# A change to a kernel

A Trainium2 kernel in raw Bass. Each change is traced through the code before it is run; then its result is given, and at the end why.

## The inputs

From the reference program:

~~~python
D_MODEL = 1024
BATCH = 1
SEQ = 256
DEPTH = 1
DEC_BATCH = 8
DEC_SEQ = 4
PAST_LEN = 2048
PAGE_SIZE = 128
D_MIX = D_MODEL
D_RET = D_MIX // 2
D_MOBA = D_MIX - D_RET
RET_HEADS = 4
RET_DK = D_RET // RET_HEADS
RET_DV = D_RET // RET_HEADS
RET_CHUNK = 128
MOBA_HEADS = 8
MOBA_HD = D_MOBA // MOBA_HEADS
MOBA_BLOCK = 256
MOBA_TOPK = 3
MOBA_Q_BLOCK = 64
N_EXPERTS = 32
TOP_K = 4
D_FF = D_MODEL
SWIGLU_LIMIT = 7.0
SWIGLU_ALPHA = 1.702
ROPE_BASE = 10000.0
EPS = 1e-5
D_IN = 4 * D_RET + 3 * D_MOBA
SPLIT_POINTS = (D_RET, 2 * D_RET, 3 * D_RET, 4 * D_RET, 4 * D_RET + D_MOBA, 4 * D_RET + 2 * D_MOBA)
NEG = -1e30
kernel_name = 'hymba_retention_moba_moe_step'
_drawn_inputs = setup_inputs
def setup_inputs(seed: int = 0) -> dict:
    key = jax.random.key(seed)
    ks = jax.random.split(key, 18)
    f32 = jnp.float32
    n_pages = PAST_LEN // PAGE_SIZE
    n_used = DEC_BATCH * n_pages
    n_phys = n_used + n_used // 4
    def nrm(k, shape, s):
        return jax.random.normal(k, shape, f32) * s
    return {
        'x_prompt': nrm(ks[0], (BATCH, SEQ, D_MODEL), 1.0),
        'x_sample': nrm(ks[1], (DEC_BATCH, DEC_SEQ, D_MODEL), 1.0),
        'cache_k': nrm(ks[2], (DEPTH, n_phys, PAGE_SIZE, MOBA_HEADS, MOBA_HD), 1.0),
        'cache_v': nrm(ks[3], (DEPTH, n_phys, PAGE_SIZE, MOBA_HEADS, MOBA_HD), 1.0),
        'state_ret': nrm(ks[4], (DEPTH, DEC_BATCH, RET_HEADS, RET_DK, RET_DV), 0.3),
        'page_table': jax.random.permutation(ks[5], n_phys)[:n_used].reshape(DEC_BATCH, n_pages).astype(jnp.int32),
        'norm1_g': 1.0 + nrm(ks[6], (DEPTH, D_MODEL), 0.02),
        'w_in': nrm(ks[7], (DEPTH, D_MODEL, D_IN), D_MODEL ** -0.5),
        'ret_norm_g': 1.0 + nrm(ks[8], (DEPTH, D_RET), 0.02),
        'w_out': nrm(ks[9], (DEPTH, D_MIX, D_MODEL), D_MIX ** -0.5),
        'norm2_g': 1.0 + nrm(ks[10], (DEPTH, D_MODEL), 0.02),
        'router_w': nrm(ks[11], (DEPTH, D_MODEL, N_EXPERTS), D_MODEL ** -0.5),
        'router_b': nrm(ks[12], (DEPTH, N_EXPERTS), 0.01),
        'w_gate_up': nrm(ks[13], (DEPTH, N_EXPERTS, D_MODEL, 2 * D_FF), D_MODEL ** -0.5),
        'b_gate_up': nrm(ks[14], (DEPTH, N_EXPERTS, 2 * D_FF), 0.01),
        'w_down': nrm(ks[15], (DEPTH, N_EXPERTS, D_FF, D_MODEL), D_FF ** -0.5),
        'b_down': nrm(ks[16], (DEPTH, N_EXPERTS, D_MODEL), 0.01),
        'final_norm_g': 1.0 + nrm(ks[17], (D_MODEL,), 0.02),
    }
def setup_inputs(seed=0):
    import zlib
    import numpy as np
    out = dict(_drawn_inputs(seed))
    spreads = {}
    factors = {'b_gate_up': 8.0, 'b_down': 8.0, 'final_norm_g': 2.853}
    for name, (base, spread) in spreads.items():
        noise = np.random.default_rng([zlib.crc32(name.encode()), seed]).standard_normal(out[name].shape)
        drawn = base * np.exp(spread * noise) if base else spread * noise
        out[name] = __import__('jax').numpy.asarray(drawn.astype(out[name].dtype))
    for name, factor in factors.items():
        out[name] = (out[name] * factor).astype(out[name].dtype)
    return out
~~~

## The kernel

This version passes the check below. Parts that the changes do not touch are left out, as marked.

~~~python
from contextlib import ExitStack
import numpy as np
import concourse.bass as bass
from concourse import mybir
F32 = mybir.dt.float32
I32 = mybir.dt.int32
U32 = mybir.dt.uint32
ALU = mybir.AluOpType
ACT = mybir.ActivationFunctionType
AXX = mybir.AxisListType.X
P = 128
D = 1024
KC = D // P
LP = 256
NS = 32
SEQS = 8
PAGES = 16
TILES = 3
TOK = LP + NS
COLS = (P, P, NS)
E = 32
F2 = 2048
SLOTS = 64
# ... lines 24 to 33 stand in the diff
RH = 4
MH = 8
SCALE = 64 ** -0.5
# ... lines 37 to 43 left out
def shape_constants():
# ... lines 45 to 49 left out
    put("ident", np.eye(P))
    put("eps", np.full((P, 1), EPS))
    put("lane", np.stack([np.arange(P) % 32, np.arange(P) % 64], 1))
    half = 64
    inv = (np.float32(10000.0) ** (-np.arange(half, dtype=np.float32) / half)).astype(np.float32)
    pos = [np.arange(P), P + np.arange(P), PAGES * P + np.arange(NS) % 4]
    ang = [(p.astype(np.float32)[:, None] * inv[None]).astype(np.float32) for p in pos]
    for name, f in (("cos", np.cos), ("sin", np.sin)):
        t = np.zeros((P, TILES * half), np.float32)
        for n, a in enumerate(ang):
            t[: len(a), n * half:(n + 1) * half] = f(a.astype(np.float64))
# ... lines 61 to 67 left out
    same = seq[:, None] == seq[None, :]
# ... lines 69 to 96 left out
    table, at = {"late": (first_late, 0)}, 0
# ... lines 98 to 104 left out
    def bank(self):
        return self.banks[self.n % 2]
# ... lines 107 to 124 left out
def build_kernel(nc, t, table, outs):
    with ExitStack() as ctx:
# ... lines 127 to 132 left out
        psum = ctx.enter_context(nc.psum_tensor("psum", [P, 8, 512], F32))
        def at(start, *dims):
            flat = arena[:, start:start + int(np.prod(dims))]
            if len(dims) == 1:
                return flat
# ... lines 138 to 145 stand in the diff
        kt_sb = at(DN, 2, 4 * 512)
        x_sb = at(DN + 4096, TILES, D)
# ... lines 148 to 161 left out
        ident = const("ident")
        cur = C0 + ncols
        gain = at(cur, 28); cur += 28
# ... lines 165 to 174 left out
        HT = cur; cur += 2304
        h_t = at(HT, KC, TOK)
        Z = cur; cur += 4608
# ... lines 178 to 183 left out
        SR = cur; cur += 4096
        s_raw = at(SR, 2, PAGES * P)
        Q = cur; cur += 3328
        mq_t = at(Q, 4, TOK)
        mk_t = at(Q + 1152, 4, TOK)
# ... lines 189 to 195 stand in the diff
        turn_1 = at(MX, TILES, RH, 64)
        q_t32 = at(SR, P)
        o_sb = (at(SR + 1024, 512), mv_s)
# ... lines 199 to 211 left out
        v_blk = at(SR, SEQS, P)
        y = at(SR, TILES, D)
        f_gain = at(SR + 3072, D)
        h2_t = at(HT, KC, TOK)
        hn = at(Z, TILES, D)
        out2 = at(Z + 3072, D)
        y_quarters = at(Z + 4096, 256)
        xt = at(HT, KC, P)
# ... lines 220 to 224 left out
        sel = at(MX, TILES, 2, SLOTS)
# ... lines 226 to 230 left out
        squares = at(HT, D)
        y_out = hn
# ... lines 233 to 244 left out
        before = at(Q + 1114, 2, 64)
# ... lines 246 to 256 left out
        iota, earlier, ones = late_const("iota"), late_const("earlier"), late_const("ones")
# ... lines 258 to 271 left out
        BLOCKS = [4, 5, 6, 0, 1, 2, 3]
        SLOT = [0, 1, 2, 0, 1, 2, 0]
        late_in, st2_stored = sem("late_in"), sem("st2_stored")
        consts_in, tables_in, gains_in, pages_in, router_in = map(sem, (
            "consts_in", "tables_in", "gains_in", "pages_in", "router_in"))
# ... lines 277 to 306 left out
        wt_in = [sem(f"wt_in{i}") for i in range(RING)]
        w_used, u_read, esel_ready, hn_copied, quarters_ready = map(sem, (
            "w_used", "u_read", "esel_ready", "hn_copied", "quarters_ready"))
# ... lines 310 to 318 left out
        mark = {}
        block = ctx.enter_context(nc.Block())
        def wait_all(engine, marks):
            for semaphore, value in marks:
                engine.wait_ge(semaphore, value)
# ... lines 324 to 328 left out
        UNITS_IN = (3, 3, 3, 3, 3, 4, 3, 3, 4, 3, 0, 0, 0, 0)
        assert sum(UNITS_IN) == K_UNITS
        @block.tensor
        def _(pe):
            A = Ring((0, 1), a_full, a_empty)
            V = Ring((2, 3), d_full, d_empty)
            mm, tr = nc.tensor.matmul, nc.tensor.transpose
            def transposes(ring, blocks, rows=P):
# ... lines 337 to 339 left out
                for src in blocks:
                    m = src.shape[1]
                    last = tr(psum[0:m, b, col:col + rows], src, ident[0:rows, 0:rows])
                    col += rows
# ... lines 344 to 347 left out
            pe.sem_inc(u_read, 1)
            pe.wait_ge(consts_in, 16)
# ... lines 350 to 357 stand in the diff
                for ring, k0 in ((A, 0), (V, 4)):
                    n = transposes(ring, [x_sb[:, tile, k * P:(k + 1) * P] for k in range(k0, k0 + 4)])
# ... lines 360 to 363 left out
            def sample_part(b):
# ... lines 365 to 367 left out
                for k in range(KC):
                    for j in range(4):
                        last = mm(psum[NS * j:NS * (j + 1), A.bank(), 0:P],
# ... lines 371 to 373 left out
            def k_unit(u):
# ... lines 375 to 382 left out
                for x in range(4):
                    for c in range(4):
                        last = mm(psum[NS * c:NS * (c + 1), bank, P * (n % 4):P * (n % 4 + 1)],
# ... lines 386 to 388 left out
            def prompt_part(b, tile):
                units = UNITS_IN[2 * b + tile]
                first = sum(UNITS_IN[0:2 * b + tile])
# ... lines 392 to 395 left out
                for k in range(KC):
                    last = mm(psum[:, bank, :], h_t[:, k, tile * P:(tile + 1) * P],
# ... lines 398 to 400 left out
                    for u in range(first + units * k // KC, first + units * (k + 1) // KC):
                        k_unit(u)
                return n
            def slot_transposes(slot):
                return [transposes(A, [z[0:COLS[tile], slot, tile, c * P:(c + 1) * P] for c in range(4)],
# ... lines 406 to 424 left out
            for g in range(2):
                for c in range(4):
                    last = mm(psum[NS * c:NS * (c + 1), 5, NS * g:NS * (g + 1)],
# ... lines 428 to 449 left out
            def own_transposes(g):
                pe.wait_ge(own_probs, g + 1)
                V.wait_empty(pe)
                tr(psum[0:NS, V.bank(), 0:P], own_s[:, g, :], ident)
                pe.wait_ge(o_recip, g + 1)
                for s in range(4):
                    last = mm(psum[NS * s:NS * (s + 1), V.bank(), P:P + 1], ident[:, s::4], sm[:, g, 50:51],
                              start=True, stop=True)
                return V.filled(last)
            def values(v, n_pt, n_own=None):
                g, q = v // 4, v % 4
                pe.wait_ge(a_empty, n_pt)
                if q == 0:
# ... lines 463 to 465 left out
                    for s in range(4):
                        mm(psum[NS * s:NS * (s + 1), 6 + g, :], pt_own[0:NS, g, s::4],
                           mv_s[0:NS, :], start=True, stop=False, skip_group_check=True)
                for x in range(2):
                    pe.wait_ge(v_in[x], 64 * (v + 1))
                    for r in range(2):
                        for s in range(4):
                            j = 2 * x + r
                            last = mm(psum[NS * s:NS * (s + 1), 6 + g, :],
                                      pt_sb[:, v % 2, j * P + s:(j + 1) * P:4],
                                      v_raw[:, x, s, 512 * r:512 * (r + 1)], start=False,
                                      stop=q == 3 and j == 3, skip_group_check=True)
# ... lines 478 to 489 left out
            for u in range(6):
                V.wait_empty(pe)
                heads = HEADS0[4 * u:4 * u + 4] if u < 2 else HEADS1[2 * (u - 2):2 * (u - 2) + 2]
                for n, h in enumerate(heads):
                    r = 64 * (h % 2)
                    tile, w = (0, P) if u < 2 else (1, LP)
                    last = mm(psum[:, V.bank(), n * w:(n + 1) * w],
# ... lines 497 to 505 left out
            mark["block6"] = (a_full, A.n)
# ... lines 507 to 516 left out
            for half, ring in ((0, A), (1, V)):
                ring.wait_empty(pe)
                b = ring.bank()
                for c in range(2):
                    for u in range(2):
                        h = 2 * (2 * half + c) + u
# ... lines 523 to 528 left out
                        last = mm(o[:, P:LP], z[:, 2, 1, 64 * h:64 * (h + 1)],
# ... lines 530 to 535 left out
            for src, sample_ring in ((rot_q, A), (rot_k, V)):
                for tile, ring in ((0, A), (1, V), (2, sample_ring)):
                    r = COLS[tile]
                    rt.append((ring, transposes(ring, [src[0:r, tile, c, :] for c in range(4)], r)))
# ... lines 540 to 547 left out
            for tile in range(3):
# ... lines 549 to 551 left out
                for h in range(RH):
                    last = mm(psum[0:w, V.bank(), h * w:(h + 1) * w], rk_t[:, h, lo:lo + w],
# ... lines 554 to 557 left out
            for tile, ring in ((0, A), (1, V)):
                ring.wait_empty(pe)
                for h in range(RH):
                    last = mm(psum[:, ring.bank(), h * P:(h + 1) * P], k_dec[:, tile, h, :],
# ... lines 562 to 572 left out
            def output_part(tile, half, bank, chunks):
                for k in chunks:
                    last = mm(psum[:, bank, :], mix_t[:, k, tile * P:(tile + 1) * P],
                              win[:, (7 + half) % 3, k, :], start=k == 4, stop=k == 3,
                              skip_group_check=True)
                return last
            def output_sample(half):
                A.wait_empty(pe)
                for k in range(KC):
                    for j in range(4):
                        last = mm(psum[NS * j:NS * (j + 1), A.bank(), 0:P], mix_t[:, k, LP:TOK],
                                  win[:, (7 + half) % 3, k, j * P:(j + 1) * P],
                                  start=k == 0, stop=k == KC - 1)
                mark[f"w_out_s{half}"] = (a_empty, A.filled(last))
            def retention_output(tile):
                A.wait_empty(pe)
                for h in range(RH):
                    o = psum[:, A.bank(), h * P:(h + 1) * P]
                    last = mm(o, sc_p[:, tile, h, :], z_rv[:, tile, h * P:(h + 1) * P],
                              start=True, stop=tile == 0, skip_group_check=True)
                    if tile == 1:
                        last = mm(o, qd_t[:, h, :], st1[:, h, :], start=False, stop=True,
                                  skip_group_check=True)
                mark["ret_out"] = (a_empty, A.filled(last))
            def sample_retention_output():
                A.wait_empty(pe)
                o = [psum[NS * h:NS * (h + 1), A.bank(), 0:P] for h in range(RH)]
                for h in range(RH):
                    mm(o[h], sc_s[0:NS, h, :], z_rv[0:NS, 2, h * P:(h + 1) * P],
                       start=True, stop=False, skip_group_check=True)
                for s in range(SEQS):
                    for h in range(RH):
                        last = mm(o[h], qdm_flat[:, h, NS * s:NS * (s + 1)], state[:, s, h, :],
                                  start=False, stop=s == SEQS - 1, skip_group_check=True)
# ... lines 607 to 610 left out
            def sample_state(h):
                pe.wait_ge(vblk_ready, h + 1)
                for half in range(2):
                    V.wait_empty(pe)
                    last = mm(psum[:, V.bank(), :], k_dec[0:NS, 2, h, :],
                              v_blk[0:NS, 4 * half:4 * half + 4, :], start=True, stop=True)
# ... lines 617 to 646 left out
            def logits(tile):
                w = COLS[tile]
                for k in range(KC):
                    last = mm(psum[0:w, LOGITS[tile], E * tile:E * (tile + 1)], h2_t[:, k, tile * P:tile * P + w],
                              rw[:, k, :], start=k == 0, stop=k == KC - 1)
                return last
            def norm_transposes(tile):
                for ring, k0 in ((A, 0), (V, 4)):
                    transposes(ring, [hn[:, tile, k * P:(k + 1) * P] for k in range(k0, k0 + 4)])
# ... lines 656 to 667 left out
            transposes(A, [hn[0:NS, 2, k * P:(k + 1) * P] for k in range(KC)], NS)
# ... lines 669 to 681 left out
            def count(tile, lhs, src, **flags):
                return mm(psum[:, 5, E * tile:E * (tile + 1)], lhs, picked[:, src, :],
                          skip_group_check=True, **flags)
# ... lines 685 to 689 left out
            pe.wait_ge(picked_ready, 3)
            count(1, earlier, 1, start=False, stop=True)
# ... lines 692 to 707 stand in the diff
                if kk == 1:
                    last.then_inc(xt_full, 1)
            def combine(m, units):
                for u in units:
                    tile, half = u // 2, u % 2
                    if u >= 2:
                        pe.wait_ge(comb_added, m * 5 + (u - 1))
                    if u < 4:
                        last = mm(psum[:, 3 + half, :], sgt[:, P * tile:P * (tile + 1)],
                                  out2[:, 512 * half:512 * (half + 1)], start=True, stop=True)
                    else:
                        for j in range(4):
                            last = mm(psum[NS * j:NS * (j + 1), 3, 0:256], sgt[:, 2 * P:2 * P + NS],
                                      out2[:, 256 * j:256 * (j + 1)], start=True, stop=True)
                    last.then_inc(comb_full, 1)
            def bias(n, e):
                pe.wait_ge(u_read, n * 2 + (e + 1))
                for b, g in ((0, 0), (1, 1), (0, 1), (1, 0)):
                    mm(psum[64 * g:64 * (g + 1), b, :], esel[E * b:E * (b + 1), e, :],
                       bgu[E * b:E * (b + 1), g, :], start=True, stop=False, skip_group_check=True)
            def turn_a(n, e):
                pe.wait_ge(a_ready, n * 2 + (e + 1))
                for m in range(4):
                    last = tr(psum[:, 5, P * m:P * (m + 1)], a_sb[:, m::4], ident)
                last.then_inc(at_full, 1)
            def combine_last(m):
# ... lines 734 to 736 left out
                for u in range(6):
                    tile, half = u // 2, u % 2
# ... lines 739 to 741 left out
                    mm(psum[0:w, 3 + half, :], sgt[:, P * tile:P * tile + w],
                       out2[:, 512 * half:512 * (half + 1)], start=True, stop=True)\
                        .then_inc(comb_full, 1)
            def pair(n, landed, ahead):
                pe.wait_ge(xt_ready, n + 1)
                pe.wait_ge(esel_ready, n + 1)
# ... lines 748 to 763 stand in the diff
                        pe.wait_ge(out_ready, n * 2 + 1)
                        combine(n, range(2))
# ... lines 766 to 769 left out
                        for tile in range(3):
                            last = tr(psum[:, 7, P * tile:P * (tile + 1)],
                                      selg[:, tile].rearrange("p a b -> p (a b)"), ident)
                        last.then_inc(sgt_full, 1)
                    else:
# ... lines 775 to 778 left out
                        if ahead:
                            gather(n + 1, 1)
# ... lines 781 to 796 stand in the diff
            for tile in range(TILES):
                last = count(3, ones, tile, start=tile == 0, stop=tile == TILES - 1)
            last.then_inc(rank_full, 1)
            pe.wait_ge(gates_ready, 1)
            for tile in range(3):
                last = tr(psum[0:E, 2, P * tile:P * (tile + 1)], gates[:, tile, 0:E], ident)
            last.then_inc(gt_full, 1)
            pe.wait_ge(bias_in, 48)
# ... lines 805 to 814 stand in the diff
            pair(PAIRS - 2, in_turn(PAIRS // 2 - 1, 0), True)
            pair(PAIRS - 1, in_turn(PAIRS // 2 - 1, 1), False)
# ... lines 817 to 828 left out
        def _(act):
# ... lines 830 to 835 left out
            def copy(out, in_, scale=1.0):
                return nc.scalar.activation(out, in_, ACT.Copy, scale=scale)
            def evacuate(out, rows=P, width=512):
                A.wait_full(act)
                A.emptied(copy(out, psum[0:rows, A.bank(), 0:width]))
# ... lines 841 to 845 left out
            def evacuate_scaled(dst, w, tile, chunks, gains):
                A.wait_full(act)
                for n, k in enumerate(chunks):
                    ins = copy(dst[:, k, tile * P:tile * P + w],
                               psum[:, A.bank(), n * w:(n + 1) * w], scale=gains[:, k:k + 1])
                A.emptied(ins)
            def evacuate_t(dst, tile):
                w = COLS[tile]
                A.wait_full(act)
                A.emptied(copy(dst[:, 0:4, tile * P:tile * P + w],
# ... lines 856 to 858 left out
            def square(tile):
                r = COLS[tile]
                act.wait_ge(x_in[tile], 16)
                link(nc.scalar.activation(at(MX, D)[0:r], x_sb[0:r, tile, :], ACT.Square,
                                          accum_out=stat[0:r, tile:tile + 1]))
            def square_root(tiles):
                nc.scalar.activation(stat[:, 3 + tiles.start:3 + tiles.stop], stat[:, tiles], ACT.Sqrt,
                                     scale=1.0 / D, bias=const("eps")).then_inc(x_rms, 1)
            square(2)
            square_root(slice(2, 3))
            act.wait_ge(x_rstd, 1)
            copy(x_sb[0:NS, 2, :], x_sb[0:NS, 2, :], scale=stat[0:NS, 8:9]).then_inc(x_scaled, 1)
            act.wait_ge(d_empty, 1)
            evacuate_scaled(h_t, P, 0, range(4), gain)
            evacuate_scaled(h_t, P, 1, range(4), gain)
            evacuate_scaled(h_t, NS, 2, range(KC), gain)
            square(0)
            square(1)
            square_root(slice(0, 2))
            act.wait_ge(x_rstd, 2)
            act.wait_ge(zeroed, 2)
            def evacuate_block(dst, tile=0):
                A.wait_full(act)
                A.emptied(copy(dst[:, tile, :], psum[:, A.bank(), :], scale=stat[:, 6 + tile:7 + tile]))
# ... lines 883 to 886 left out
            def probabilities(g):
                act.wait_ge(soft_bias, g + 1)
                for b in range(8):
                    s = s_raw[:, g, 256 * b:256 * (b + 1)]
                    ins = nc.scalar.activation(s, s, ACT.Exp, bias=sm[:, g, 24 + b:25 + b],
                                               scale=SCALE, accum_out=sm[:, g, 40 + b:41 + b])
                ins.then_inc(probs_ready, 1)
                nc.scalar.activation(own_s[:, g, :], own_s[:, g, :], ACT.Exp,
                                     bias=sm[:, g, 32:33], scale=SCALE,
# ... lines 896 to 915 left out
            for u in range(2):
                for g in range(2):
                    dst = q_own[64 * u:64 * (u + 1), g, :, 16 * u:16 * (u + 1)]
                    src = mq_t[64 * u:64 * (u + 1), :, LP + 16 * g:LP + 16 * (g + 1)]
                    ins = copy(dst.rearrange("p c (i s) -> p c s i", i=4), src.rearrange("p c (s i) -> p c s i", s=4))
# ... lines 921 to 947 left out
            for b in range(MH):
                ins = nc.scalar.activation(s_prompt[:, b, :], s_prompt[:, b, :], ACT.Exp,
                                           bias=pm[:, 16 + b:17 + b], scale=SCALE,
                                           accum_out=pm[:, 32 + b:33 + b])
            for h in range(MH):
                s = s_prompt[:, 8 + 2 * h:10 + 2 * h, :]
                ins = nc.scalar.activation(s, s, ACT.Exp, bias=pm[:, 24 + h:25 + h], scale=SCALE,
# ... lines 955 to 984 left out
            nc.scalar.activation(stat[:, 36:48], stat[:, 24:36], ACT.Sqrt, scale=1.0 / P,
                                 bias=const("eps")).then_inc(std_ready, 1)
            evacuate_pt(7)
            evacuate_scaled(mix_t, P, 0, range(4), gain[:, 16:20])
            evacuate_scaled(mix_t, NS, 2, range(4), gain[:, 16:20])
            def root(n, tile):
                act.wait_ge(y_ready, n + 1)
                link(nc.scalar.activation(hn[:, tile, :], y[:, tile, :], ACT.Square,
                                          accum_out=stat[:, 9 + tile:10 + tile]))
                nc.scalar.activation(stat[:, 12 + tile:13 + tile], stat[:, 9 + tile:10 + tile], ACT.Sqrt,
                                     scale=1.0 / D, bias=const("eps")).then_inc(y_std, 1)
            def scaled(n, tile):
                act.wait_ge(y_rstd, n + 1)
                copy(hn[:, tile, :], y[:, tile, :], scale=stat[:, 15 + tile:16 + tile])\
# ... lines 999 to 1006 left out
            evacuate_scaled(h2_t, P, 0, range(4), gain[:, 8:16])
            evacuate_scaled(h2_t, NS, 2, range(KC), gain[:, 8:16])
            root(2, 1)
            scaled(2, 1)
            evacuate_scaled(h2_t, P, 1, range(4), gain[:, 8:16])
            act.wait_ge(hn_ready, 2)
            copy(hn[NS:2 * NS, 2, :], hn[0:NS, 2, :]).then_inc(hn_copied, 1)
            act.wait_ge(d4_ready, 1)
            nc.scalar.activation(top_w, top_w, ACT.Exp).then_inc(e4_ready, 1)
            def gathered(n):
# ... lines 1017 to 1023 stand in the diff
                    act.wait_ge(glu_ready, n * 2 + (e + 1))
                    nc.scalar.activation(sg_sb, g_sb, ACT.Sigmoid, scale=ALPHA).then_inc(sigm_ready, 1)
                    act.wait_ge(at_full, n * 2 + (e + 1))
                    copy(at_sb.rearrange("p q t -> p (q t)"), psum[:, 5, :]).then_inc(at_ready, 1)
                    if e == 0:
                        act.wait_ge(sgt_full, n + 2)
# ... lines 1030 to 1036 stand in the diff
                    ins.then_inc(out_ready, 1)
            gathered(0)
            with act.Fori(0, PAIRS - 1) as n:
# ... lines 1040 to 1048 left out
            for tile in range(3):
# ... lines 1050 to 1052 left out
                nc.scalar.activation(stat[:, 53 + tile:54 + tile], stat[:, 50 + tile:51 + tile], ACT.Sqrt,
                                     scale=1.0 / D, bias=const("eps")).then_inc(sq_ready, 1)
        @block.vector
        def _(dve):
# ... lines 1057 to 1063 left out
            def evacuate(out, rows=P, width=512):
                V.wait_full(dve)
                V.emptied(v.tensor_copy(out, psum[0:rows, V.bank(), 0:width]))
# ... lines 1067 to 1071 left out
            def evacuate_scaled(dst, w, tile, chunks, gains):
                V.wait_full(dve)
                for n, k in enumerate(chunks):
                    ins = v.tensor_scalar(dst[:, k, tile * P:tile * P + w],
# ... lines 1076 to 1078 left out
            def evacuate_t(dst, tile):
                w = COLS[tile]
                V.wait_full(dve)
                V.emptied(v.tensor_copy(dst[:, 0:4, tile * P:tile * P + w],
                                        psum[:, V.bank(), 0:4 * w].rearrange("p (c w) -> p c w", c=4)))
            evacuate(gain, width=28)
            dve.wait_ge(pages_in, 16)
            for s in range(4):
                part = slice(32 * s, 32 * (s + 1))
                ins = v.tensor_scalar(k_rows[part].rearrange("p (g n) -> p g n", g=2),
                                      page_all[part].rearrange("p (g s n) -> p s g n", g=2, s=4)[:, s],
                                      32.0, const("lane")[part, 0:1], ALU.mult, ALU.add)
# ... lines 1091 to 1094 left out
            evacuate_scaled(h_t, P, 0, range(4, 8), gain)
            evacuate_scaled(h_t, P, 1, range(4, 8), gain)
# ... lines 1097 to 1100 left out
            def k_transposes(first, last):
                for u in range(first, last):
# ... lines 1103 to 1113 left out
            for j in range(2):
                part = slice(64 * j, 64 * (j + 1))
                ins = v.tensor_scalar(v_rows_new[part], page_all[part].rearrange("p (s m two) -> p s m two", s=SEQS, two=2)
                                      [:, :, :, j], 64.0, const("lane")[part, 1:2], ALU.mult, ALU.add)
            link(ins)
            v.tensor_copy(v_rows, v_rows_new).then_inc(v_rows_ready, 1)
            for s in range(4):
                for c in range(4):
                    src = q_t32[32 * c:32 * (c + 1), :].rearrange("p (u w g s i) -> p s u g w i", u=2, w=2, g=2, s=4)
                    for u in range(2):
                        dst = qk[32 * s:32 * (s + 1), :, 4 * c + 2 * u:4 * c + 2 * u + 2,
                                 16 * u + s:16 * (u + 1):4]
                        ins = v.tensor_copy(dst, src[:, s, u])
# ... lines 1127 to 1152 left out
            def heads_to_mix(g):
                V.wait_full(dve)
                ps = psum[:, V.bank(), :].rearrange("p (c s h i) -> p c s h i", c=4, s=4, h=MH)
                for c in range(4):
                    for u in range(2):
                        dst = mix_t[64 * u:64 * (u + 1), 4 + c, LP + 16 * g:LP + 16 * (g + 1)]
                        ins = v.tensor_copy(dst.rearrange("p (s i) -> p s i", s=4),
# ... lines 1160 to 1179 left out
            def rotate(w, waits):
                for semaphore, value in waits:
                    dve.wait_ge(semaphore, value)
# ... lines 1183 to 1193 left out
            for u in range(6):
# ... lines 1195 to 1199 left out
                else:
                    h = 2 * (u - 2)
                    dst = s_prompt[:, 8 + 2 * h:12 + 2 * h, :].rearrange("p (h b) t -> p h b t", h=2)
                    src = psum[:, V.bank(), :].rearrange("p (h b t) -> p h b t", h=2, b=2)
# ... lines 1204 to 1229 left out
            for semaphore, value in mark["prompt_o"]:
                dve.wait_ge(semaphore, value)
# ... lines 1232 to 1260 left out
            def new_states(h):
                for half in range(2):
                    V.wait_full(dve)
                    s = state[:, 4 * half:4 * half + 4, h, :]
# ... lines 1265 to 1293 left out
            evacuate_scaled(mix_t, P, 1, range(4), gain[:, 16:20])
            heads_to_mix(1)
            dve.wait_ge(y_in, 32)
            lo, hi = slice(0, 512), slice(512, D)
# ... lines 1298 to 1313 left out
            evacuate_scaled(h2_t, P, 0, range(4, 8), gain[:, 8:16])
# ... lines 1315 to 1317 left out
            evacuate_scaled(h2_t, P, 1, range(4, 8), gain[:, 8:16])
            def one_hot(n, slots, first, gated):
                dst = selg if gated else sel
                wide = [P, TILES, 2, SLOTS]
                r = rankm[:, :, bass.ds(first, 2)].unsqueeze(3).broadcast_to(wide)
                i = slots.unsqueeze(1).unsqueeze(1).broadcast_to(wide)
                if not gated:
                    v.tensor_tensor(dst, i, r, ALU.is_equal).then_inc(sel_ready, 1)
                    return
                v.tensor_tensor(dst, i, r, ALU.is_equal).then_inc(selg_eq, 1)
                dve.wait_ge(selg_eq, n + 1)
                w = gates[:, :, bass.ds(first, 2)].unsqueeze(3).broadcast_to(wide)
                v.tensor_tensor(dst, dst, w, ALU.mult).then_inc(selg_ready, 1)
# ... lines 1331 to 1382 left out
            def choose_bias(first):
                v.tensor_copy(esel[0:2 * E], late_const("expert")[0:2 * E, bass.ds(first, 2)].unsqueeze(2)
                              .broadcast_to([2 * E, 2, SLOTS]))\
                    .then_inc(esel_ready, 1)
# ... lines 1387 to 1393 stand in the diff
                    v.tensor_scalar(two(l_sb), u[:, :, :, 1], LIMIT, -LIMIT, ALU.min, ALU.max)\
                        .then_inc(u_read, 1)
# ... lines 1396 to 1406 left out
            def added(n):
                for i in range(5):
                    tile, half = i // 2, i % 2
                    dve.wait_ge(comb_full, n * 5 + (i + 1))
                    if i < 4:
                        dst, got = y[:, tile, 512 * half:512 * (half + 1)], psum[:, 3 + half, :]
                    else:
                        dst, got = y_quarters, psum[:, 3, 0:256]
                    v.tensor_tensor(dst, got, dst, ALU.add).then_inc(comb_added, 1)
            def added_last(n, units):
                for i in units:
                    tile, half = i // 2, i % 2
                    w = COLS[tile]
                    dve.wait_ge(comb_full, n * 5 + (i + 1))
                    dst = y[0:w, tile, 512 * half:512 * (half + 1)]
                    v.tensor_tensor(dst, psum[0:w, 3 + half, :], dst, ALU.add).then_inc(comb_added, 1)
# ... lines 1423 to 1440 left out
            with dve.If(more > 0):
# ... lines 1442 to 1464 left out
                with dve.Fori(PAIRS, more + PAIRS) as n:
                    first = dve.value_load(work_i[0:1, 0, bass.ds(n - PAIRS, 1)], min_val=0, max_val=E - 2)
# ... lines 1467 to 1470 left out
                    one_hot(n, slots, first, False)
                    dve.wait_ge(sgt_full, n + 1)
                    one_hot(n, slots, first, True)
                    choose_bias(first)
# ... lines 1475 to 1497 left out
        def _(pool):
# ... lines 1499 to 1537 left out
            pool.wait_ge(*mark["block6"])
# ... lines 1539 to 1571 left out
        def _(sp):
            head = table["lane"][0] + 2
            sp.dma_start(consts[:, 0:head], t["shape_consts"][:, 0:head]).then_inc(consts_in, 16)
            sp.dma_start(x_sb[0:NS, 2, :], x_s).then_inc(x_in[2], 16)
            sp.dma_start(x_sb[:, 0, :], x_p[:, 0, :]).then_inc(x_in[0], 16)
# ... lines 1577 to 1583 stand in the diff
                if b >= 3:
                    sp.wait_ge(*mark[f"block{b - 3}"])
                src = w_in[:, :, 512 * BLOCKS[b]:512 * (BLOCKS[b] + 1)] if b < 7 else \
                    w_out[:, :, 512 * (b - 7):512 * (b - 6)]
                sp.dma_start(win[:, b % 3], src).then_inc(win_in[b % 3], 16)
            def store(prompt, sampled, slot, done):
                sp.dma_start(prompt[0, 0].rearrange("(t p) h d -> p t (h d)", p=P),
                             z[:, slot, 0:2, :]).then_inc(done, 16)
                sp.dma_start(sampled[0].rearrange("s i h d -> (s i) (h d)"),
                             z[0:NS, slot, 2, :]).then_inc(done, 16)
# ... lines 1594 to 1605 left out
            load_block(7)
            load_block(8)
            wait_all(sp, mark["prompt_t"])
# ... lines 1609 to 1625 stand in the diff
                .then_inc(router_in, 16)
            sp.wait_ge(*mark["pt7"])
            sp.wait_ge(y_zero, 1)
            sp.dma_start(y[:, 0:2, :], x_p).then_inc(y_in, 16)
# ... lines 1630 to 1654 stand in the diff
                    sp.wait_ge(w_used, i * TURN + (u + 1))
                    load_part(i * 4 + part // PARTS, part % PARTS, part % RING)
            for part in range(RING + (E * PARTS - RING) // TURN * TURN, E * PARTS):
                sp.wait_ge(w_used, part - RING + 1)
                load_turn(part)
            more = extra_pairs(sp)
            with sp.If(more > 0):
                sp.wait_ge(work_ready, 1)
# ... lines 1663 to 1669 stand in the diff
            for tile in range(2):
                sp.wait_ge(yo_ready, tile + 1)
# ... lines 1672 to 1680 left out
_INS = ["x_prompt", "x_sample", "cache_k", "cache_v", "state_ret", "page_table", "norm1_g", "w_in",
        "ret_norm_g", "w_out", "norm2_g", "router_w", "router_b", "w_gate_up", "b_gate_up",
# ... lines 1683 to 1698 left out
~~~

## The check

Each version is built for the chip and then run in the instruction-level simulator with its race detector on. The run must end, and the outputs must be finite and agree with the reference within bounds. A version can fail by a data race, a semaphore race, a deadlock, NaN or inf, wrong values, a read of memory that it has not written, or a refusal by the build. The simulator fills memory that was never written with NaN and refuses most reads of bytes that still belong to an earlier tile. The race detector takes semaphore waits and drains, with what follows from them, as order. Queue order serves between TensorE's matmuls and transposes, except in the row-tile case below; on another engine it does not order a compute instruction's write after an earlier compute instruction's read, whatever the distance. It also counts as data races, when nothing orders them, two engines on one PSUM bank and 32-partition quadrant, reads included; two matmuls from different row tiles of one tiling mode into one bank and quadrant; and two Pool instructions in which different Q7 cores both read or both write the same 16 partitions, the cores being counted from each operand's start partition. A wait on an engine's compute instruction covers its earlier compute instructions. Most reads of SBUF or PSUM bytes last written under another tensor's name are refused, padding included.

## Change 1, to the kernel above

~~~diff
--- before.py
+++ after.py
@@ -24,10 +24,10 @@
 PAIRS = E // 2
 ROUNDS = -(-TOK // SLOTS)
 EXTRA = 18
-RING = 8
-WSLOT = 4096
-PLACE = (0, 6, 7, 4, 5, 3, 1, 2)
-PARTS = 6
+RING = 4
+WSLOT = 8192
+PLACE = (3, 2, 0, 1)
+PARTS = 3
 BIG = 1.0e4
 NEG = -1.0e30
 EPS = 1e-5
@@ -138,8 +138,8 @@
             names = "abcd"[:len(dims)]
             return flat.rearrange(f"p ({' '.join(names)}) -> p {' '.join(names)}",
                                   **dict(zip(names, dims)))
-        gate_slot = [at(WSLOT * place, 2, F2) for place in PLACE]
-        down_slot = [at(WSLOT * place, 4, D) for place in PLACE]
+        gate_slot = [at(WSLOT * place, 4, F2) for place in PLACE]
+        down_slot = [at(WSLOT * place, 2, 4, D) for place in PLACE]
         win = at(0, 3, KC, 512)
         state = at(12288, SEQS, RH, P)
         DN = 16384
@@ -189,7 +189,7 @@
         qk = at(Q + 2304, 2, 16, NS)
         MX = cur; cur += 2304
         mix_t = at(MX, KC, TOK)
-        gain2_in = at(SR + 256, 256)
+        gain2_in = at(SR + 256, 512)
         q_own = at(MX + D, 2, 4, NS)
         k_rows = at(MX + D + 256, 2 * PAGES).bitcast(U32)
         v_rows_new = at(MX + D + 288, SEQS, PAGES // 2).bitcast(U32)
@@ -350,8 +350,8 @@
             pe.wait_ge(gains_in, 64)
             V.wait_empty(pe)
             tr(psum[:, V.bank(), 0:20], gain_in[0:20, :], ident[0:20, 0:20])
-            for m in range(2):
-                last = tr(psum[:, V.bank(), 20 + 4 * m:24 + 4 * m], gain2_in[0:4, m::2], ident[0:4, 0:4])
+            for m in range(4):
+                last = tr(psum[:, V.bank(), 20 + 2 * m:22 + 2 * m], gain2_in[0:2, m::4], ident[0:2, 0:2])
             V.filled(last)
             for tile in range(2):
                 pe.wait_ge(x_in[tile], 16)
@@ -692,16 +692,16 @@
             count(2, ones, 1, start=False, stop=True).then_inc(rank_full, 1)
             def gather(n, kk):
                 pe.wait_ge(sel_ready, n + 1)
-                for m in range(2):
+                for m in range(2 * kk, 2 * kk + 2):
                     for bank in range(2):
-                        cols = slice(512 * bank + 256 * kk + m, 512 * bank + 256 * (kk + 1), 2)
-                        o = psum[:, 6 + bank, P * (2 * kk + m):P * (2 * kk + m + 1)]
+                        cols = slice(512 * bank + m, 512 * (bank + 1), 4)
+                        o = psum[:, 6 + bank, P * m:P * (m + 1)]
                         for tile in range(2):
                             mm(o, hn[:, tile, cols], sel[:, tile].rearrange("p a b -> p (a b)"),
                                start=tile == 0, stop=False, skip_group_check=True)
                     for bank in range(2):
-                        cols = slice(512 * bank + 256 * kk + m, 512 * bank + 256 * (kk + 1), 2)
-                        o = psum[:, 6 + bank, P * (2 * kk + m):P * (2 * kk + m + 1)]
+                        cols = slice(512 * bank + m, 512 * (bank + 1), 4)
+                        o = psum[:, 6 + bank, P * m:P * (m + 1)]
                         rows = slice(NS * bank, NS * (bank + 1))
                         last = mm(o, hn[rows, 2, cols], sel[rows, 2].rearrange("p a b -> p (a b)"),
                                   start=False, stop=True, skip_group_check=True)
@@ -748,16 +748,16 @@
                 bias(n, 0)
                 for e in range(2):
                     lhs = slice(SLOTS * e, SLOTS * (e + 1))
-                    for kk in range(4):
+                    for kk in range(2):
                         slot, value = landed(PARTS * e + kk)
                         pe.wait_ge(wt_in[slot], value)
-                        for m in range(2):
+                        for m in range(4):
                             for b in range(2):
                                 for g in range(2):
                                     c = 1024 * g + 512 * b
-                                    last = mm(psum[64 * g:64 * (g + 1), b, :], xt[:, 2 * kk + m, lhs],
+                                    last = mm(psum[64 * g:64 * (g + 1), b, :], xt[:, 4 * kk + m, lhs],
                                               gate_slot[slot][:, m, c:c + 512], start=False,
-                                              stop=kk == 3 and m == 1, skip_group_check=True)
+                                              stop=kk == 1 and m == 3, skip_group_check=True)
                         last.then_inc(w_used, 1)
                     if e == 0:
                         pe.wait_ge(sgt_ready, n + 1)
@@ -781,16 +781,16 @@
                         pe.wait_ge(comb_added, n * 5 + 5)
                     pe.wait_ge(at_ready, n * 2 + (e + 1))
                     pe.wait_ge(out_ready, n * 2 + (e + 1))
+                    slot, value = landed(PARTS * e + 2)
+                    pe.wait_ge(wt_in[slot], value)
                     for q in range(2):
-                        slot, value = landed(PARTS * e + 4 + q)
-                        pe.wait_ge(wt_in[slot], value)
                         for m in range(4):
                             for g in range(2):
                                 last = mm(psum[64 * g:64 * (g + 1), 2, :],
                                           at_sb[:, m, SLOTS * q:SLOTS * (q + 1)],
-                                          down_slot[slot][:, m, 512 * g:512 * (g + 1)],
+                                          down_slot[slot][:, q, m, 512 * g:512 * (g + 1)],
                                           start=q == 0 and m == 0, stop=q == 1 and m == 3)
-                        last.then_inc(w_used, 1)
+                    last.then_inc(w_used, 1)
             pe.wait_ge(hn_copied, 1)
             gather(0, 0)
             gather(0, 1)
@@ -805,10 +805,10 @@
             pe.sem_inc(out_ready, 1)
             pe.sem_inc(sgt_full, 1)
             def in_turn(i, half):
-                return lambda part: ((12 * half + part) % RING, i * 48 + 16 * ((12 * half + part) // RING + 1))
+                return lambda part: ((6 * half + part) % RING, i * 96 + 32 * ((6 * half + part) // RING + 1))
             def in_extra(n):
-                return lambda part: (part % RING, n * 32 + (16 * (part // RING) - 112)) if part % RING < 4 else \
-                    (part, n * 16 + 144)
+                return lambda part: (part % RING, n * 64 + (32 * (part // RING) - 224)) if part % RING < 2 else \
+                    (part, n * 32 + 288)
             with pe.Fori(0, PAIRS // 2 - 1) as i:
                 pair(i * 2, in_turn(i, 0), True)
                 pair(i * 2 + 1, in_turn(i, 1), True)
@@ -1017,7 +1017,7 @@
                 act.wait_ge(xt_full, n + 1)
                 for k in range(KC):
                     ins = copy(xt[:, k, :], psum[:, 6 + k // 4, P * (k % 4):P * (k % 4 + 1)],
-                               scale=gain[:, 20 + 4 * (k % 2) + k // 2:21 + 4 * (k % 2) + k // 2])
+                               scale=gain[:, 20 + 2 * (k % 4) + k // 4:21 + 2 * (k % 4) + k // 4])
                 ins.then_inc(xt_ready, 1)
             def pair(n, ahead):
                 for e in range(2):
@@ -1030,7 +1030,7 @@
                         copy(sgt, psum[:, 7, 0:TILES * P]).then_inc(sgt_ready, 1)
                     elif ahead:
                         gathered(n + 1)
-                    act.wait_ge(w_used, n * 12 + PARTS * (e + 1))
+                    act.wait_ge(w_used, n * 6 + PARTS * (e + 1))
                     for g in range(2):
                         ins = copy(out2[64 * e:64 * (e + 1), 512 * g:512 * (g + 1)],
                                    psum[64 * g:64 * (g + 1), 2, :])
@@ -1387,7 +1387,7 @@
             def pair(n, ahead):
                 for e in range(2):
                     m = n * 2 + e
-                    dve.wait_ge(w_used, n * 12 + (PARTS * e + 4))
+                    dve.wait_ge(w_used, n * 6 + (PARTS * e + 2))
                     u = psum[:, 0:2, :].rearrange("p b (f two) -> p b f two", two=2)
                     two = lambda w: w.rearrange("p (b f) -> p b f", b=2)
                     v.tensor_scalar(two(g_sb), u[:, :, :, 0], LIMIT, None, ALU.min).then_inc(glu_ready, 1)
@@ -1577,7 +1577,7 @@
             sp.dma_start(gain_in[0:8, :], t["norm1_g"][0].rearrange("(k p) -> k p", p=P)).then_inc(gains_in, 16)
             sp.dma_start(gain_in[8:16, :], t["norm2_g"][0].rearrange("(k p) -> k p", p=P)).then_inc(gains_in, 16)
             sp.dma_start(gain_in[16:20, :], t["ret_norm_g"][0].rearrange("(k p) -> k p", p=P)).then_inc(gains_in, 16)
-            sp.dma_start(gain2_in[0:4, :], t["norm2_g"][0].rearrange("(k c) -> k c", k=4)).then_inc(gains_in, 16)
+            sp.dma_start(gain2_in[0:2, :], t["norm2_g"][0].rearrange("(k c) -> k c", k=2)).then_inc(gains_in, 16)
             sp.dma_start(page_all, t["page_table"].rearrange("s n -> (s n)").partition_broadcast(P)).then_inc(pages_in, 16)
             sp.dma_start(x_sb[:, 1, :], x_p[:, 1, :]).then_inc(x_in[1], 16)
             def load_block(b):
@@ -1609,17 +1609,21 @@
             sp.dma_start(state.rearrange("p s h v -> p (s h) v"),
                          t["state_ret"][0].rearrange("s h k v -> k (s h) v")).then_inc(state_in, 16)
             def load_part(e, part, slot):
-                if part < 4:
+                if part < 2:
                     src = w_gu[e] if isinstance(e, int) else w_gu[bass.ds(e, 1)].rearrange("a d f -> (a d) f")
-                    src, dst = src[256 * part:256 * (part + 1), :], gate_slot[slot]
+                    for half in range(2):
+                        first = 512 * part + 256 * half
+                        sp.dma_start(gate_slot[slot][64 * half:64 * (half + 1)],
+                                     src[first:first + 256, :].rearrange("(p m) n -> p m n", p=64))\
+                            .then_inc(wt_in[slot], 16)
                 else:
                     src = w_dn[e] if isinstance(e, int) else w_dn[bass.ds(e, 1)].rearrange("a d f -> (a d) f")
-                    src, dst = src[512 * (part - 4):512 * (part - 3), :], down_slot[slot]
-                sp.dma_start(dst, src.rearrange("(p m) n -> p m n", p=P)).then_inc(wt_in[slot], 16)
+                    for half in range(2):
+                        sp.dma_start(down_slot[slot][:, half],
+                                     src[512 * half:512 * (half + 1), :].rearrange("(p m) n -> p m n", p=P))\
+                            .then_inc(wt_in[slot], 16)
             def load_turn(t):
                 load_part(t // PARTS, t % PARTS, t % RING)
-            sp.wait_ge(*mark["block6"])
-            load_turn(0)
             sp.wait_ge(kdec_ready, 1)
             sp.dma_start(rw, t["router_w"][0].rearrange("(k p) e -> p k e", p=P)).then_inc(router_in, 16)
             sp.dma_start(rb, t["router_b"][0:1].partition_broadcast(P).rearrange("p a e -> p (a e)"))\
@@ -1630,25 +1634,22 @@
             sp.dma_start(y[0:NS, 2, :], x_s).then_inc(y_in, 16)
             sp.dma_start(f_gain, t["final_norm_g"].partition_broadcast(P)).then_inc(fg_in, 16)
             sp.wait_ge(v_used, V_SETS)
-            load_turn(1)
-            load_turn(2)
+            load_turn(0)
             sp.wait_ge(st2_ready, 1)
             sp.dma_start(late, t["shape_consts"][:, ncols:ncols + late_cols]).then_inc(late_in, 16)
             sp.wait_ge(ret_ready, 1)
             sp.wait_ge(*mark["vblk3"])
-            load_turn(3)
-            load_turn(4)
+            load_turn(1)
             sp.wait_ge(state_stored, 16)
             for b in range(2):
                 sp.dma_start(bgu[E * b:E * (b + 1)],
                              t["b_gate_up"][0].rearrange("e (g b c) -> b e g c", g=2, b=2)[b]).then_inc(bias_in, 16)
-            load_turn(5)
             sp.wait_ge(moe_zero, 1)
             sp.dma_start(out2[0:E, :], t["b_down"][0]).then_inc(bias_in, 16)
             sp.wait_ge(*mark["w_out"])
-            load_turn(6)
-            load_turn(7)
-            TURN = 24
+            load_turn(2)
+            load_turn(3)
+            TURN = 12
             with sp.Fori(0, (E * PARTS - RING) // TURN) as i:
                 for u in range(TURN):
                     part = RING + u
@@ -1663,7 +1664,7 @@
                 with sp.Fori(PAIRS, more + PAIRS) as n:
                     e = sp.value_load(work_i[0:1, 0, bass.ds(n - PAIRS, 1)], min_val=0, max_val=E - 2)
                     for part in range(2 * PARTS):
-                        sp.wait_ge(w_used, n * 12 + max(0, part - RING + 1))
+                        sp.wait_ge(w_used, n * 6 + max(0, part - RING + 1))
                         load_part(e + part // PARTS, part % PARTS, part % RING)
             with sp.Else():
                 sp.nop()
~~~

### Trace

1. Hunks in order.
 - Constants: RING 4, WSLOT 8192, PLACE (3,2,0,1), PARTS 3.
 - Slot views: gate [4, 2048], down [2, 4, 1024].
 - `gain2_in` grows to 512 columns.
 - The PE gain transposes change to four of two rows.
 - `gather` strides by 4 into banks 6 and 7.
 - The `pair` gate loop becomes 2 x 4, and the down part waits and counts once.
 - `in_turn` and `in_extra` get new values.
 - The ACT gain column for `xt` changes, as do the ACT and DVE `w_used` values.
 - On SP, `gain2_in` is loaded as two rows, and `load_part` issues two DMAs of +16.
 - `load_turn` calls move, the `block6` wait goes, TURN is 12, and the extra-pair wait changes.

2. Slot sizes. 4 x 2048 = 8192 and 2 x 4 x 1024 = 8192, both equal to WSLOT. Four slots cover 0..32768 elements, the same span as 8 x 4096. `at` has names for up to four dims and three are used. `wt_in` has RING = 4 entries and slot indices are mod 4.

3. Placement against old tenants. `win` is 0..12288 in thirds of 4096, `state` is 12288..16384, and DN starts at 16384.
 - Turn 0 goes to place 3, 24576..32768, after `sp.wait_ge(v_used, V_SETS)`. Old turns 1 and 2 (places 6 and 7) took exactly those bytes after the same wait.
 - Turn 1 goes to place 2, 16384..24576, after `ret_ready` and `mark["vblk3"]`. Old turns 3 and 4 (places 4 and 5) did the same.
 - Turn 2 goes to place 0, 0..8192, thirds 0 and 1 of `win`. Third 1 holds block 7, read by `win[:, (7 + half) % 3, ...]`. It follows `mark["w_out"]`.
 - Turn 3 goes to place 1, 8192..16384, third 2 of `win` plus `state`. It follows both `mark["w_out"]` and `state_stored` 16, the pair that guarded old turns 5 and 7.

4. The removed wait. `sp.wait_ge(*mark["block6"])` protected third 0 of `win` for the old turn 0. Could the w_out mark miss the block 6 reads? The PE issues block 6 before `output_part`. MATMULs complete in program order, so a wait on the later matmul covers them. The other DMAs behind the removed wait are `rw` and `rb`, still behind `kdec_ready`. Their addresses are in left-out lines, so nothing is concluded from them.

5. Gate data. For part kk and half h, partition 64h + p', index m holds row 512kk + 256h + 4p' + m. With p = 64h + p' this is 512kk + 4p + m. The source slice is 256 rows with p=64, so m = 4, and the destination is [64, 4, 2048]. The shapes match. A partition's run is 32 KiB, below the 64 KiB row length named in the Trainium skill's DMA page.

6. Gather. `slice(512 * bank + m, 512 * (bank + 1), 4)` has 128 entries, so partition p gets d = 512 bank + 4p + m, at bank 6 + bank, segment m. `gathered` reads for k `psum[:, 6 + k // 4, P * (k % 4)...]`, so `xt[:, k]` holds d = 512(k//4) + 4p + k%4. The matmul pairs `xt[:, 4 * kk + m]` with `gate_slot[slot][:, m]`, the same d. k = 5 gives 512 + 4p + 1 on both sides.

7. PSUM flags in `gather`. Each m opens a group in banks 6 and 7 and finishes both with the 32-row matmuls before the next m. The next start clears bits in the bank, but the finished segment needs no further addition. Row tile 0:32 writes bank 6 and 32:64 writes bank 7, never a shared bank. kk = 0 still covers segments 0 and 1, and kk = 1 segments 2 and 3, so the columns used beside the bank 7 `sgt` transposes are as before.

8. Gain. `gain2_in[0:2, m::4]` is [2, 128]. Its transpose fills columns 20+2m and 21+2m with norm2_g[512r + 4p + m] for r = 0, 1. The last column is 27, within 28. ACT reads column 20 + 2(k%4) + k//4: k = 5 gives 23 = 20 + 2 + 1, which is m = 1, r = 1. Correct. `gains_in` still receives four DMAs, 64.

9. Does the growth of `gain2_in` to SR+256..SR+768 collide? `q_t32` ends at SR+128 and `o_sb` starts at SR+1024. `s_raw` and `v_blk` cover SR but serve later stages. `gain_in` and `page_all` are placed in left-out lines, so an overlap at SR+512..768 cannot be shown or excluded.

10. Down data. `down_slot[slot][:, half]` holds rows 512 half + 4p + m. The PE uses `down_slot[slot][:, q, m, ...]` with `at_sb[:, m, SLOTS * q...]`, the same pairing as the old two slots. Both DMAs must land before the single `wt_in` wait passes, since it asks for 32 more.

11. `w_used`. Per expert there are two gate increments and one down, so 6 per pair.
 - DVE waits 6n + 3e + 2, the gate end of expert e.
 - ACT waits 6n + 3(e+1), the down end.
 - For n = 0, e = 1 these are 5 and 6.
 - For n = 15, e = 1 they are 95 and 96, with 96 parts in all.

12. `wt_in` in the main turns. 12 parts per i use each slot three times, 96 counts. At i = 0, half 0, part 0 asks slot 0 for 32 and part 4 asks for 64. Half 1, part 5 is 11, slot 3, 96. At i = 3 part 0 asks for 320 = 9 x 32 + 32. At i = 7 the last asks for 768 = 24 x 32. Each matches the load count.

13. Two DMAs share a semaphore. Could a later load fill the count? SP reloads a slot only after `w_used` for its previous part, which the PE raises after passing the slot's wait. Only that part's two DMAs can be outstanding, and the wait needs both full sixteens.

14. SP loop. (96-4)//12 = 7 trips.
 - Trip 0, u = 0 loads part 4 (expert 1, part 1, slot 0) after `w_used` 1.
 - Trip 3, u = 5 is global part 45: expert 12 + 3 = 15, part 0, slot 1, wait 42. Part 41, the previous tenant, is the 42nd.
 - Trip 6, u = 11 is part 87, wait 84.
 - The tail runs 88..95. Part 88 waits 85, part 95 waits 92.

 Every wait asks only for parts already loaded, so no cycle appears.

15. Extra pairs. At n = 16, slots 0 and 1 expect 1024 - 224 = 800, then 832 for parts 4 and 5. Slots 2 and 3 expect 512 + 288 = 800. At n = 17 they expect 864, 896 and 832, matching 64 and 32 counts per pair. SP waits 6n for parts 0..3, then 6n+1 and 6n+2 for parts 4 and 5, whose slots held parts 0 and 1.

16. Weighing. Row mapping, gain columns, counts and the prefetch guards all agree. The riskiest new access is the 8192-element load at place 1, over both `win` and `state`. `sp.wait_ge(*mark["w_out"])` after `state_stored` closes it. The unseen neighbours of `gain2_in` remain as residual doubt. The forecast is that the version passes.

Verdict before the run: it passes the check (chance of passing: 84 in 100).

### Result

The version passed the check. It also gave the right result on a Trainium2 chip.

## Why change 1 passed

A near version failed with a data race:

~~~text
PsumBankConflict: PSUM bank conflict (core 0): PE WRITE(psum) and the earlier PE WRITE(psum) both use PSUM bank 6, partitions 0-31, and nothing orders them: the earlier instruction is PE instruction #1434 and engine PE is only synchronized with PE instructions through #1429. PSUM collision: two Tensor Engine matmuls from different row tiles (stationary operands at SBUF partitions 0 and 32, tiling mode 32x128) write the same PSUM bank quadrant (partitions 0-127 and 0-127) without ordering. The PE array runs different row tiles of one tiling mode concurrently; on trn2 this is NRT error 1004 (PSUM_COLLISION) at 4 or more fp32 columns per matmul and silently wrong sums at 1-2 columns.
[cut]
~~~

From that version to this one:

~~~diff
--- before.py
+++ after.py
@@ -693,17 +693,17 @@
             def gather(n, kk):
                 pe.wait_ge(sel_ready, n + 1)
-                for m in range(4):
-                    cols = slice(512 * kk + m, 512 * (kk + 1), 4)
-                    o = psum[:, 6 + kk, P * m:P * (m + 1)]
-                    for tile in range(2):
-                        mm(o, hn[:, tile, cols], sel[:, tile].rearrange("p a b -> p (a b)"),
-                           start=tile == 0, stop=False, skip_group_check=True)
-                    if m % 2:
-                        for x in range(2):
-                            cols = slice(512 * kk + m - 1 + x, 512 * (kk + 1), 4)
-                            o = psum[:, 6 + kk, P * (m - 1 + x):P * (m + x)]
-                            rows = slice(NS * x, NS * (x + 1))
-                            last = mm(o, hn[rows, 2, cols], sel[rows, 2].rearrange("p a b -> p (a b)"),
-                                      start=False, stop=True, skip_group_check=True)
+                for m in range(2 * kk, 2 * kk + 2):
+                    for bank in range(2):
+                        cols = slice(512 * bank + m, 512 * (bank + 1), 4)
+                        o = psum[:, 6 + bank, P * m:P * (m + 1)]
+                        for tile in range(2):
+                            mm(o, hn[:, tile, cols], sel[:, tile].rearrange("p a b -> p (a b)"),
+                               start=tile == 0, stop=False, skip_group_check=True)
+                    for bank in range(2):
+                        cols = slice(512 * bank + m, 512 * (bank + 1), 4)
+                        o = psum[:, 6 + bank, P * m:P * (m + 1)]
+                        rows = slice(NS * bank, NS * (bank + 1))
+                        last = mm(o, hn[rows, 2, cols], sel[rows, 2].rearrange("p a b -> p (a b)"),
+                                  start=False, stop=True, skip_group_check=True)
                 if kk == 1:
                     last.then_inc(xt_full, 1)
~~~

The easiest place to break was the sample part of `gather`. It contracts 32 rows, and `rows = slice(NS * bank, NS * (bank + 1))` starts at partition 0 or 32, which are two row tiles. The same index picks the output, `psum[:, 6 + bank, P * m:P * (m + 1)]`. Row tile 0 therefore always writes bank 6 and row tile 32 always writes bank 7. Both groups finish before the next `m` starts.

The near version took both row tiles, `rows = slice(NS * x, NS * (x + 1))`, into one bank, `psum[:, 6 + kk, ...]`. At `kk` = 0, `m` = 1, the `x` = 0 and `x` = 1 matmuls go to bank 6 from partitions 0 and 32 with no wait between them. They are likely the reported pair. Its message names bank 6, stationary partitions 0 and 32, and tiling mode 32x128.

The deciding rule is in the message and in the Trainium skill's PSUM page: different row tiles of one tiling mode may not write one bank and quadrant unordered. In-order issue on TensorE does not help, and disjoint columns do not either. The row mapping also stays right: `xt[:, 4 * kk + m]` and `gate_slot[slot][:, m]` both hold row 512kk + 4p + m. This version passed on the chip. The near version on the chip: not run.

The trace in hindsight. The forecast was right. Step 7 decided it: "Row tile 0:32 writes bank 6 and 32:64 writes bank 7, never a shared bank." Steps 5, 6, 8 and 10 close the data mapping, and steps 11 to 15 the counts; recounted, 768 per slot, waits 42, 84, 85 and 92, and 800, 832, 864 and 896 all hold. One sentence of step 4 is false: `rw` and `rb` are not the only other DMAs behind the removed `block6` wait. Every later SP load, such as those of `y`, `f_gain`, `late` and `bgu`, was queued behind it too, and each still has its own earlier waits. Step 4 also rests on the left-out line that sets `mark["w_out"]`, and step 9 on the left-out places of `gain_in` and `page_all`. The pass shows no harmful overlap or early load there. Step 16 ranked the load at place 1 as riskiest, while the near run shows the bank choice in `gather` was the closer danger.

To carry over. When a change regroups matmuls that contract 32 rows from different start partitions, check that each row tile keeps its own PSUM bank within a run of unordered matmuls; separate columns of one bank are not enough.
